# Expert-output stores to y_rows moved from ScalarE block DMAs to GpSimd indirect scatters of occupied slots

A Trainium2 kernel in raw Bass, reviewed for correctness before it was run.

## The reference

~~~python
import jax, jax.numpy as jnp
from jax import lax
import numpy as np
D_MODEL = 1024
BATCH = 1
SEQ = 512
DEPTH = 1
GRID_W = 64
D_CONV = 512
CONV_K = 31
NA_HEADS = 8
NA_HEAD_DIM = 64
D_NA = NA_HEADS * NA_HEAD_DIM
D_IN = 2 * D_CONV + 3 * D_NA
D_MIX = D_CONV + D_NA
WIN_H = 8
WIN_W = 16
QB = WIN_W
KBW = 2 * WIN_W
N_COL_BLOCKS = GRID_W // QB
N_EXPERTS = 32
TOP_K = 4
D_FF = D_MODEL
SWIGLU_LIMIT = 7.0
SWIGLU_ALPHA = 1.702
MOE_BLOCK = 128
EPS = 1e-5
kernel_name = "hybrid_conformer_conv_natten2d_moe_encoder"
def rmsnorm(x, g):
    xf = x.astype(jnp.float32)
    y = xf * lax.rsqrt(jnp.mean(xf * xf, axis=-1, keepdims=True) + EPS) * g.astype(jnp.float32)
    return y.astype(x.dtype)
def conformer_conv(a, g, conv_w, conv_b, ln_g, ln_b):
    u = a * jax.nn.sigmoid(g)
    u = lax.conv_general_dilated(
        u, conv_w[:, None, :].astype(u.dtype), window_strides=(1,),
        padding=[(CONV_K // 2, CONV_K // 2)],
        dimension_numbers=("NWC", "WIO", "NWC"),
        feature_group_count=D_CONV) + conv_b
    uf = u.astype(jnp.float32)
    mu = jnp.mean(uf, axis=-1, keepdims=True)
    var = jnp.mean(jnp.square(uf - mu), axis=-1, keepdims=True)
    un = (uf - mu) * lax.rsqrt(var + EPS) * ln_g.astype(jnp.float32) + ln_b.astype(jnp.float32)
    return jax.nn.silu(un).astype(a.dtype)
def neighbourhood_attention(q, k, v, rpb):
    B, S, H, Dh = q.shape
    rows = S // GRID_W
    kh = min(WIN_H, rows)
    scale = Dh ** -0.5
    qg = q.reshape(B, rows, N_COL_BLOCKS, QB, H, Dh)
    kg = k.reshape(B, rows, GRID_W, H, Dh)
    vg = v.reshape(B, rows, GRID_W, H, Dh)
    col = jnp.arange(GRID_W, dtype=jnp.int32).reshape(N_COL_BLOCKS, QB)
    c0 = jnp.clip(col - WIN_W // 2, 0, GRID_W - WIN_W)
    blk_start = jnp.clip(jnp.arange(N_COL_BLOCKS, dtype=jnp.int32) * QB - WIN_W // 2, 0, GRID_W - KBW)
    key_col = blk_start[:, None] + jnp.arange(KBW, dtype=jnp.int32)[None, :]
    col_valid = (key_col[:, None, :] >= c0[:, :, None]) & (key_col[:, None, :] < c0[:, :, None] + WIN_W)
    dcol_idx = jnp.clip(key_col[:, None, :] - col[:, :, None], -(WIN_W - 1), WIN_W - 1) + (WIN_W - 1)
    valid = col_valid[None, :, None, :, None, :]
    def row_fn(args):
        i, q_row = args
        r0 = jnp.clip(i - kh // 2, 0, rows - kh)
        k_slab = lax.dynamic_slice_in_dim(kg, r0, kh, axis=1)
        v_slab = lax.dynamic_slice_in_dim(vg, r0, kh, axis=1)
        k_blk = k_slab[:, :, key_col]
        v_blk = v_slab[:, :, key_col]
        s = jnp.einsum("bnqhd,brnkhd->bnhqrk", q_row, k_blk,
                       preferred_element_type=jnp.float32) * scale
        drow_idx = r0 + jnp.arange(kh, dtype=jnp.int32) - i + (WIN_H - 1)
        bias = rpb[:, drow_idx[None, None, :, None], dcol_idx[:, :, None, :]]
        s = s + jnp.moveaxis(bias, 0, 1)[None].astype(jnp.float32)
        s = jnp.where(valid, s, jnp.float32(-1e30))
        p = jax.nn.softmax(s.reshape(B, N_COL_BLOCKS, H, QB, kh * KBW), axis=-1)
        p = p.reshape(B, N_COL_BLOCKS, H, QB, kh, KBW).astype(v.dtype)
        return jnp.einsum("bnhqrk,brnkhd->bnqhd", p, v_blk)
    out = lax.map(row_fn, (jnp.arange(rows, dtype=jnp.int32), jnp.moveaxis(qg, 1, 0)))
    return jnp.moveaxis(out, 0, 1).reshape(B, S, H * Dh)
def mixer(xn, w_in, b_in, conv_w, conv_b, ln_g, ln_b, rpb, w_out, b_out):
    B, S, _ = xn.shape
    proj = jnp.einsum("bsd,de->bse", xn, w_in) + b_in
    glu_a, glu_g, q, k, v = jnp.split(
        proj, [D_CONV, 2 * D_CONV, 2 * D_CONV + D_NA, 2 * D_CONV + 2 * D_NA], axis=-1)
    conv_out = conformer_conv(glu_a, glu_g, conv_w, conv_b, ln_g, ln_b)
    na_out = neighbourhood_attention(q.reshape(B, S, NA_HEADS, NA_HEAD_DIM),
                                     k.reshape(B, S, NA_HEADS, NA_HEAD_DIM),
                                     v.reshape(B, S, NA_HEADS, NA_HEAD_DIM), rpb)
    mixed = jnp.concatenate([conv_out, na_out], axis=-1)
    return jnp.einsum("bse,ed->bsd", mixed, w_out) + b_out
def moe(xn, w_router, b_router, w_gate, b_gate, w_up, b_up, w_down, b_down):
    B, S, D = xn.shape
    T = B * S
    xt = xn.reshape(T, D)
    logits = (xt @ w_router + b_router).astype(jnp.float32)
    top_vals, top_idx = lax.top_k(logits, TOP_K)
    gates = jax.nn.softmax(top_vals, axis=-1)
    tk = T * TOP_K
    exp_flat = top_idx.reshape(tk)
    tok_flat = jnp.arange(tk, dtype=jnp.int32) // TOP_K
    gate_flat = gates.reshape(tk)
    order = jnp.argsort(exp_flat)
    s_exp, s_tok, s_gate = exp_flat[order], tok_flat[order], gate_flat[order]
    sizes = jnp.bincount(exp_flat, length=N_EXPERTS).astype(jnp.int32)
    offsets = jnp.cumsum(sizes) - sizes
    padded = (sizes + MOE_BLOCK - 1) // MOE_BLOCK * MOE_BLOCK
    pad_ends = jnp.cumsum(padded)
    pad_offsets = pad_ends - padded
    dest = pad_offsets[s_exp] + jnp.arange(tk, dtype=jnp.int32) - offsets[s_exp]
    cap = tk + N_EXPERTS * MOE_BLOCK
    n_blocks = cap // MOE_BLOCK
    tok_pad = jnp.zeros((cap,), jnp.int32).at[dest].set(s_tok)
    gate_pad = jnp.zeros((cap,), jnp.float32).at[dest].set(s_gate)
    blk_exp = jnp.minimum(
        jnp.searchsorted(pad_ends, jnp.arange(n_blocks, dtype=jnp.int32) * MOE_BLOCK, side="right"),
        N_EXPERTS - 1).astype(jnp.int32)
    x_blocks = xt[tok_pad].reshape(n_blocks, MOE_BLOCK, D)
    def expert_block(args):
        xb, e = args
        gt = jnp.minimum(xb @ w_gate[e] + b_gate[e], SWIGLU_LIMIT)
        up = jnp.clip(xb @ w_up[e] + b_up[e], -SWIGLU_LIMIT, SWIGLU_LIMIT)
        hdn = (up + 1.0) * (gt * jax.nn.sigmoid(SWIGLU_ALPHA * gt))
        return hdn @ w_down[e] + b_down[e]
    y = lax.map(expert_block, (x_blocks, blk_exp)).reshape(cap, D)
    y = y * gate_pad[:, None].astype(y.dtype)
    out = jax.ops.segment_sum(y, tok_pad, num_segments=T)
    return out.reshape(B, S, D)
def setup_inputs(seed: int = 0) -> dict:
    key = jax.random.key(seed)
    ks = jax.random.split(key, 22)
    def nrm(k, shape, scale):
        return jax.random.normal(k, shape, jnp.float32) * scale
    return {
        "x": nrm(ks[0], (BATCH, SEQ, D_MODEL), 1.0),
        "g_mix": 1.0 + nrm(ks[1], (DEPTH, D_MODEL), 0.02),
        "w_in": nrm(ks[2], (DEPTH, D_MODEL, D_IN), D_MODEL ** -0.5),
        "b_in": nrm(ks[3], (DEPTH, D_IN), 0.01),
        "conv_w": nrm(ks[4], (DEPTH, CONV_K, D_CONV), CONV_K ** -0.5),
        "conv_b": nrm(ks[5], (DEPTH, D_CONV), 0.01),
        "ln_g": 1.0 + nrm(ks[6], (DEPTH, D_CONV), 0.02),
        "ln_b": nrm(ks[7], (DEPTH, D_CONV), 0.01),
        "rpb": nrm(ks[8], (DEPTH, NA_HEADS, 2 * WIN_H - 1, 2 * WIN_W - 1), 0.02),
        "w_out": nrm(ks[9], (DEPTH, D_MIX, D_MODEL), D_MIX ** -0.5),
        "b_out": nrm(ks[10], (DEPTH, D_MODEL), 0.01),
        "g_ffn": 1.0 + nrm(ks[11], (DEPTH, D_MODEL), 0.02),
        "w_router": nrm(ks[12], (DEPTH, D_MODEL, N_EXPERTS), D_MODEL ** -0.5),
        "b_router": nrm(ks[13], (DEPTH, N_EXPERTS), 0.01),
        "w_gate": nrm(ks[14], (DEPTH, N_EXPERTS, D_MODEL, D_FF), D_MODEL ** -0.5),
        "b_gate": nrm(ks[15], (DEPTH, N_EXPERTS, D_FF), 0.01),
        "w_up": nrm(ks[16], (DEPTH, N_EXPERTS, D_MODEL, D_FF), D_MODEL ** -0.5),
        "b_up": nrm(ks[17], (DEPTH, N_EXPERTS, D_FF), 0.01),
        "w_down": nrm(ks[18], (DEPTH, N_EXPERTS, D_FF, D_MODEL), D_FF ** -0.5),
        "b_down": nrm(ks[19], (DEPTH, N_EXPERTS, D_MODEL), 0.01),
        "g_final": 1.0 + nrm(ks[20], (D_MODEL,), 0.02),
    }
def reference(x, g_mix, w_in, b_in, conv_w, conv_b, ln_g, ln_b, rpb, w_out, b_out,
              g_ffn, w_router, b_router, w_gate, b_gate, w_up, b_up, w_down, b_down, g_final):
    h = x
    for l in range(DEPTH):
        xn = rmsnorm(h, g_mix[l])
        h = h + mixer(xn, w_in[l], b_in[l], conv_w[l], conv_b[l], ln_g[l], ln_b[l],
                      rpb[l], w_out[l], b_out[l])
        xn = rmsnorm(h, g_ffn[l])
        h = h + moe(xn, w_router[l], b_router[l], w_gate[l], b_gate[l], w_up[l], b_up[l],
                    w_down[l], b_down[l])
    return rmsnorm(h, g_final)
_drawn_inputs = setup_inputs
def setup_inputs(seed=0):
    import zlib
    import numpy as np
    out = dict(_drawn_inputs(seed))
    spreads = {}
    factors = {'ln_b': 4.794,
     'rpb': 4.608,
     'b_gate': 8.0,
     'b_up': 8.0,
     'b_down': 8.0,
     'g_final': 8.702,
     'b_in': 2.667}
    for name, (base, spread) in spreads.items():
        noise = np.random.default_rng([zlib.crc32(name.encode()), seed]).standard_normal(out[name].shape)
        drawn = base * np.exp(spread * noise) if base else spread * noise
        out[name] = __import__('jax').numpy.asarray(drawn.astype(out[name].dtype))
    for name, factor in factors.items():
        out[name] = (out[name] * factor).astype(out[name].dtype)
    return out
~~~

## The kernel before

This version passed the check below.

Parts that the change does not touch are left out, as marked.

~~~python
import numpy as np
import concourse.bass as bass
from concourse import mybir
from contextlib import ExitStack
F32 = mybir.dt.float32
F32R = mybir.dt.float32r
BF16 = mybir.dt.bfloat16
I32 = mybir.dt.int32
U32 = mybir.dt.uint32
ALU = mybir.AluOpType
ACT = mybir.ActivationFunctionType
AX = mybir.AxisListType
P = 128
SEQ, D_MODEL = 512, 1024
GRID_W, N_ROWS = 64, 8
QB = 16
NQ = GRID_W // QB
D_CONV, CONV_K = 512, 31
PAD = CONV_K // 2
HEADS, HEAD_DIM = 8, 64
WIN_H, WIN_W = 8, 16
N_EXPERTS, TOP_K, D_FF = 32, 4, 1024
EPS = 1e-5
SWIGLU_LIMIT, SWIGLU_ALPHA = 7.0, 1.702
NEG = 1e30
KD = D_MODEL // P
CC = D_CONV // P
HALF = D_MODEL // 2
RPB_H, RPB_W = 2 * WIN_H - 1, 2 * WIN_W - 1
RPB_PITCH = 64
RUN = WIN_H * RPB_PITCH
CAP = 128
SMALL = CAP // 2
NO_TOKEN = 2 * SEQ
EXTRA = (SEQ - 1) // CAP
MAX_OVERFLOW = (SEQ * TOP_K - 1) // CAP
N_BLOCKS = N_EXPERTS + MAX_OVERFLOW
LATE = N_EXPERTS - 2
COLS = N_BLOCKS + 2 - N_BLOCKS % 2
NJ = NQ * TOP_K
UNITS = 7
PIECES, PIECE = 12, 2048
KPP = PIECE // D_MODEL
HIGH_RING = 4
AHEAD = HIGH_RING - 1
GATE, UP, DOWN = 0, 4, 8
RAW = D_MODEL
SILU_TOP = float(SWIGLU_ALPHA * SWIGLU_LIMIT / (1.0 + np.exp(-SWIGLU_ALPHA * SWIGLU_LIMIT)))
TAIL = 8 + PIECES * (N_EXPERTS - 1)
EXTRA_BASE = PIECES * N_EXPERTS
def encoder_kernel(nc, x, g_mix, w_in, b_in, conv_w, conv_b, ln_g, ln_b, rpb, w_out, b_out,
# ... lines 52 to 54 left out
    with ctx:
        def sem(name):
            return ctx.enter_context(nc.semaphore(name))
        rpb_pad = nc.dram_tensor("rpb_pad", [QB, HEADS * RPB_H + 1, RPB_PITCH], F32, kind="Internal").ap()
        xn2_rows = nc.dram_tensor("xn2_rows", [SEQ, D_MODEL], F32, kind="Internal").ap()
        y_rows = nc.dram_tensor("y_rows", [N_BLOCKS * CAP, D_MODEL], F32, kind="Internal").ap()
        free = [-(-nc.sbuf_base // 64) * 64]
        def area(name, shape, dt=F32):
            at = free[0]
            size = int(np.prod(shape[1:])) * (2 if dt == BF16 else 4)
            free[0] = at + -(-size // 128) * 128 if name == "area_u" else at + -(-size // 32) * 32
            return nc.alloc_sbuf_tensor_at(name, shape, dt, offset=at), at
        def sb(name, shape, dt=F32):
            return area(name, shape, dt)[0]
        def over(name, at, word, shape, dt=F32R):
            return nc.alloc_sbuf_tensor_at(name, shape, dt, offset=at + 4 * word)
        h = sb("h", [P, NQ, D_MODEL])
# ... lines 72 to 164 left out
        ROW_BUFS, ROW_SEMS = len(row_buf), 6
        y_sb = area_m[:, 1024:2048]
        bias_stage = area_m[:, 3072:4096]
        g_silu = area_t[0:CAP, 0:1024]
        u_lim = area_q[0:CAP, 0:1024]
        h_tok = area_q[0:CAP, 1024:2048]
# ... lines 171 to 174 left out
        first_tok = over("first_tok", u_at, 2048, [P, NQ, 2])
        junk_norm = [area_t[:, 0:1024], area_t[:, 1024:2048]]
        junk = area_t[:, 0:1024]
        y_tok = ring[:, :, :].rearrange("p s f -> p (s f)").rearrange("p (i d) -> p i d", d=D_MODEL)
        out_tile = [w_raw[10 + n // 2][:, (n % 2) * D_MODEL:(n % 2 + 1) * D_MODEL] for n in range(NQ)]
        rpb_tile = area_t[0:HEADS * RPB_H + 1, 2048:2048 + RPB_PITCH]
        neg_max, row_sum = (area_m[:, 3584 + 32 * i:3616 + 32 * i] for i in range(2))
        late_at = NJ * (CAP + COLS + 4)
        top_val = area_t[:, late_at:late_at + 32].rearrange("p (n j) -> p n j", n=NQ)
        top_idx = over("top_idx", t_at, late_at + 32, [P, NQ, 8], U32)
        chosen = over("chosen", t_at, late_at + 64, [P, NQ, N_EXPERTS], BF16)
        tok_tab = over("tok_tab", t_at, late_at + 128, [CAP, COLS], I32)
        gates = area_t[:, late_at + 128 + COLS:late_at + 144 + COLS].rearrange("p (n j) -> p n j", n=NQ)
        gate_neg, gate_sum = (area_q[:, 416 + NQ * i:420 + NQ * i] for i in range(2))
        first_slot, pos_i, slot = (over(name, t_at, 2048 + NJ * i, [P, NJ], I32)
                                   for i, name in enumerate(("first_slot", "pos_i", "slot")))
        ovf_exp = over("ovf_exp", t_at, 2048 + 3 * NJ, [1, MAX_OVERFLOW], I32)
        seen = area_t[0:1, 2320:2320 + MAX_OVERFLOW * N_EXPERTS].rearrange("p (b e) -> p b e", e=N_EXPERTS)
        slot_of_rank = over("slot_of_rank", t_at, 2128, [P, NJ], I32)
        slot_f, gate_of_rank, gate_extra = (area_t[:, 2128 + NJ * i:2128 + NJ * (i + 1)] for i in (1, 2, 3))
        earlier = area_t[:, 2128 + 4 * NJ:2128 + 4 * NJ + 64].rearrange("p (n a b) -> p n a b", n=NQ, a=TOP_K)
        picked_rank = area_t[:, 2128 + 5 * NJ + 64:2128 + 5 * NJ + 128].rearrange("p (n a b) -> p n a b", n=NQ, a=TOP_K)
        rank_j = area_t[:, 2128 + 4 * NJ + 64:2128 + 5 * NJ + 64]
        place_j, rank, first_j, extra_j, is_extra, blk, pos, tmp_j = (area_v[:, NJ * i:NJ * (i + 1)] for i in range(8))
        key, key_junk, place_off = (area_k[:, 32 * i:32 * i + 32] for i in range(3))
        key_col, n_below, not_first, is_small, place_2, place = (area_k[:, 96 + i:97 + i] for i in range(6))
        sorted_rhs = over("sorted_rhs", k_at, 104, [P, 3, N_EXPERTS], BF16)
        rank_place = area_k[:, 160:288].rearrange("p (n e) -> p n e", n=NQ)
        packed_f = area_k[:, 288:304]
        packed_i, upper_i = (over(name, k_at, 304 + NJ * i, [P, NJ], I32) for i, name in enumerate(("packed_i", "upper_i")))
        parts_i = over("parts_i", k_at, 336, [P, 3, NJ], I32)
        counts, n_extra, first_extra = (area_q[:, 128 + 32 * i:160 + 32 * i] for i in range(3))
        ovf_exp_f = area_v[0:1, 768:768 + MAX_OVERFLOW]
        cum = area_v[:, 640:640 + 4 * N_EXPERTS].rearrange("p (b e) -> p b e", b=2)
        ident = sb("ident", [P, P])
        mean_w, mean_at = area("mean_w", [P, P])
        sel_in = over("sel_in", mean_at, 0, [P, CAP])
        shift_sel = over("shift_sel", v_at, 896, [P, P])
        is_expert = sb("is_expert", [P, N_EXPERTS])
        ones_b = sb("ones_b", [P, P], BF16)
        before_b = sb("before_b", [P, P], BF16)
        colT, col_at = area("colT", [P, 32])
        order = over("order", col_at, 0, [P, N_EXPERTS], I32)
        convT = sb("convT", [P, P])
        logits = convT[:, :].rearrange("p (n e) -> p n e", n=NQ)
        small = sb("small", [P, 24])
        bq = small[:, 0:4]
        p_int = sb("p_int", [P, 3], I32)
        c_flt = sb("c_flt", [P, 3])
        win_lo, win_hi = small[:, 12:15], small[:, 15:18]
        iota_f = sb("iota_f", [P, 128])
        thresholds, tok_id = small[:, 8:8 + EXTRA], small[:, 4:8]
        row_gate, row_tok = small[:, 0:2], small[:, 2:4]
        row_tile = small[:, 12:20].rearrange("p (b n) -> p b n", b=2)
        minus_half, eps_col, one_col = (small[:, 20 + i:21 + i] for i in range(3))
        ss = sb("ss", [P, 3 * NQ])
        ms = sb("ms", [P, 3 * NQ])
        rstd = sb("rstd", [P, 3 * NQ])
        row_inv = area_m[:, 3680:3712]
        tok_now = sb("tok_now", [CAP, 1], I32)
        n_ovf = sb("n_ovf", [1, 1], I32)
        pair = [ctx.enter_context(nc.psum_tensor(f"pair{i}", [P, 1024], F32)) for i in range(4)]
        bank = [pair[i // 2][:, 512 * (i % 2):512 * (i % 2 + 1)] for i in range(8)]
        x_loaded = [sem(f"x_loaded{n}") for n in range(NQ)]
        win_loaded = [sem(f"win_loaded{i}") for i in range(5)]
        wout_loaded = [sem(f"wout_loaded{i}") for i in range(2)]
        raw_piece = [sem(f"raw_piece{i}") for i in range(PIECES)]
        rows_loaded = sem("rows_loaded")
        bout_added = sem("bout_added")
        stage_loaded = sem("stage_loaded")
# ... lines 245 to 249 left out
        consts_ready = sem("consts_ready")
        iotas_ready = sem("iotas_ready")
        upad_zeroed = sem("upad_zeroed")
        rpb_zeroed = sem("rpb_zeroed")
# ... lines 254 to 338 left out
        up_bias_moved = sem("up_bias_moved")
        halves_zeroed = sem("halves_zeroed")
        sorted_ready = sem("sorted_ready")
        sorted_turned = sem("sorted_turned")
# ... lines 343 to 346 left out
        xT_low_ready = sem("xT_low_ready")
        silu_done = sem("silu_done")
        u_limited = sem("u_limited")
        h_tok_ready = sem("h_tok_ready")
        h_transposed = sem("h_transposed")
        hT_high_ready = sem("hT_high_ready")
        hT_low_ready = sem("hT_low_ready")
        y_ready = sem("y_ready")
        y_stored = sem("y_stored")
        rank_step = sem("rank_step")
        ranks_ready = sem("ranks_ready")
        rows_back = [sem(f"rows_back{k}") for k in range(ROW_SEMS)]
        extra_back = [sem(f"extra_back{n}") for n in range(NQ)]
        extra_added = sem("extra_added")
        combined = sem("combined")
        ss3_ready = sem("ss3_ready")
        final_ready = sem("final_ready")
        out_stored = sem("out_stored")
        def row_bcast(ap, n, offset=0):
            return bass.AP(ap.tensor, ap.offset + offset, [[0, P], [1, n]])
        def by_block(ap):
            return ap[0].rearrange("(r n c) d -> n c r d", r=N_ROWS, c=QB)
        x_blocks, out_blocks = by_block(x), by_block(out)
        win_v = w_in[0].rearrange("(k p) f -> p k f", p=P)
# ... lines 371 to 380 left out
        KEYS = 2 * P
        OUT_BANKS = ((0, 1), (2, 3), (4, 6), (5, 7))
        PT_BANKS = (4, 6)
        ROUTE_BANKS = (4, 6, 5, 7)
        WOUT_PARTS = ((1, 2), (1, 3), (0, 2), (0, 3), (1, 0), (1, 1), (0, 0), (0, 1))
        TAP_STEPS = 18
        CENTRE_AT, SQUARE_AT, TURN_AT = 19, 20, 23
        MEAN_OF, VAR_OF = {14: 0, 15: 1, 17: 2, 18: 3}, {29: 0, 30: 1, 31: 2, 32: 3}
        next_tap, last_tap = [0] * CC, [0] * CC
        steps = [(n, hd) for n in range(NQ) for hd in range(HEADS)]
        NS = len(steps)
# ... lines 392 to 399 left out
        def _(sp):
# ... lines 401 to 407 left out
            for i, col in enumerate((1, 0, 2, 3, 4)):
                sp.dma_start(unit(1 + i), win_v[:, :, col * HALF:(col + 1) * HALF]).then_inc(win_loaded[i], 16)
            spare = y_rows[LATE * CAP:, :].rearrange("(p i) (j f) -> p (i j) f", p=CAP, f=HALF)
            sp.wait_ge(rpb_stored, 16 * QB)
            copy_size = (HEADS * RPB_H + 1) * RPB_PITCH
            for pair in range(HEADS // 2):
                if pair:
                    sp.wait_ge(tables_ready, 8 * pair)
                for r in range(N_ROWS):
                    start = (2 * pair * RPB_H + WIN_H - 1 - r) * RPB_PITCH + QB - 1
                    src = bass.AP(rpb_pad.tensor, rpb_pad.offset + start,
                                  [[copy_size - 1, QB], [RPB_H * RPB_PITCH, 2], [1, RUN]])
                    sp.dma_start(raw_bias[r::N_ROWS, :, :], src).then_inc(raw_loaded, 16)
                if pair == 0:
                    sp.wait_ge(zeros_ready, 1)
                    sp.dma_start(spare, zeros[0:CAP].unsqueeze(1).to_broadcast([CAP, spare.shape[1], spare.shape[2]])).then_inc(y_stored, 16)
                    halves = y_rows[0:LATE * CAP, :].rearrange("(m s i) (j f) -> (i j) m s f", s=4, i=SMALL, f=HALF)[:, :, 2, :]
                    sp.dma_start(halves, zeros.unsqueeze(1).to_broadcast([P, LATE // 2, HALF])).then_inc(halves_zeroed, 16)
            def load(i, e):
                sp.dma_start(w_raw[i][:, :], piece_src(i, e)).then_inc(raw_piece[i], 16)
            sp.wait_ge(proj_done, 12)
            sp.dma_start(unit(1), wout_v[:, :, HALF:]).then_inc(wout_loaded[1], 16)
            sp.wait_ge(proj_done, 20)
            sp.dma_start(unit(6), wout_v[:, :, 0:HALF]).then_inc(wout_loaded[0], 16)
            for i in range(3):
                load(i, 0)
# ... lines 434 to 444 left out
            def expert_at(b):
                return sp.value_load(order[0:1, bass.ds(b, 1)], min_val=0, max_val=N_EXPERTS - 1)
            sp.wait_ge(order_ready, 1)
            second = expert_at(1)
# ... lines 449 to 476 left out
        def _(pool):
# ... lines 478 to 486 left out
            g.affine_select(out=ident[:, :], in_=ident[:, :], compare_op=ALU.not_equal, fill=1.0,
                            base=0, pattern=[[-1, P]], channel_multiplier=1).then_inc(consts_ready, 1)
            g.affine_select(out=before, in_=before, compare_op=ALU.is_gt, fill=0.0,
                            base=0, pattern=[[1, P]], channel_multiplier=-1).then_inc(consts_ready, 1)
            g.memset(zeros, 0.0).then_inc(zeros_ready, 1)
            g.memset(rpb_tile[:, :], 0.0).then_inc(rpb_zeroed, 1)
            g.iota(iota_i[:, :], [[QB, 3], [1, QB], [0, N_ROWS]], base=0, channel_multiplier=0).then_inc(iotas_ready, 1)
            pool.wait_ge(consts_ready, 8)
            g.tensor_copy(before_b[:, :], before).then_inc(consts_ready, 1)
            g.iota(p_int[:, 0:1], [[0, 1]], base=0, channel_multiplier=1).then_inc(iotas_ready, 1)
            g.iota(iota_f[:, :], [[1, 128]], base=0, channel_multiplier=0,
                   allow_small_or_imprecise_dtypes=True).then_inc(iotas_ready, 1)
            g.iota(tok_id[:, :], [[P, NQ]], base=-NO_TOKEN, channel_multiplier=1,
                   allow_small_or_imprecise_dtypes=True).then_inc(iotas_ready, 1)
            g.iota(thresholds[:, :], [[CAP, EXTRA]], base=CAP, channel_multiplier=0,
                   allow_small_or_imprecise_dtypes=True).then_inc(iotas_ready, 1)
            g.memset(area_u[:, :], 0.0).then_inc(upad_zeroed, 1)
            pool.wait_ge(rpb_zeroed, 1)
# ... lines 505 to 507 left out
                g.tensor_scalar(ms[:, i:i + 1], ss[:, i:i + 1], 1.0 / D_MODEL, EPS, ALU.mult, ALU.add).then_inc(ms_ready, 1)
                pool.wait_ge(ms_ready, i + 1)
                g.tensor_tensor(rstd[:, i:i + 1], ms[:, i:i + 1], minus_half[:, :], ALU.pow).then_inc(rstd_ready, 1)
            for n in range(NQ):
                pool.wait_ge(ss_ready, n + 1)
                rstd_of(n, ss_ready)
            pool.wait_ge(rpb_tile_loaded, 16)
            for c in range(QB):
                pool.dma_start(rpb_pad[c], rpb_tile[:, :]).then_inc(rpb_stored, 16)
            pool.wait_ge(xn_ready, NQ)
            pool.wait_ge(tables_ready, 4 * HEADS)
            for n in range(NQ):
                pool.dma_start(h[:, n, :], row_bcast(b_out, D_MODEL), accum_op=ALU.add).then_inc(bout_added, 16)
            for n in range(NQ):
                pool.wait_ge(ss2_ready, n + 1)
                rstd_of(NQ + n, ss2_ready)
            def gather(b, first_row=0):
                if not (isinstance(b, int) and b == 0):
                    g.tensor_copy(tok_now[:, :], tok_tab[:, bass.ds(b, 1)])
                    pool.drain()
                g.indirect_dma_start(out=xg[first_row:CAP, :], out_offset=None, in_=xn2_rows,
                                     in_offset=bass.IndirectOffsetOnAxis(ap=tok_now[0:CAP - first_row, 0:1], axis=0),
                                     bounds_check=SEQ - 1, oob_is_err=False).then_inc(xg_loaded, 16)
            pool.wait_ge(table_ready, 1)
# ... lines 532 to 534 left out
            def select_in(e):
                g.tensor_copy(sel_in[:, :], is_expert[:, bass.ds(e, 1)].to_broadcast([P, CAP])).then_inc(sel_in_ready, 1)
            def select_half(e):
                g.tensor_copy(shift_sel[SMALL:, SMALL:], is_expert[SMALL:, bass.ds(e, 1)].to_broadcast([SMALL, SMALL])).then_inc(sel_in_ready, 1)
                pool.drain()
            def expert_at(b):
                return pool.value_load(order[0:1, bass.ds(b, 1)], min_val=0, max_val=N_EXPERTS - 1)
            def gather_next(b, first_row=0):
                pool.wait_ge(xg_loaded, 16 * b)
                pool.wait_ge(xg_transposed, b)
                gather(b, first_row)
            def pool_pass(j, small):
                gather_next(j + 2, SMALL if small else 0)
                e = expert_at(j + 2)
                pool.wait_ge(piece_used, PIECES * j + 8 + UP + 1)
                pool.wait_ge(xg_loaded, 16 * (j + 3))
                (select_half if small else select_in)(e)
            g.memset(shift_sel[:, 0:SMALL].bitcast(F32), 0.0)
            g.tensor_copy(shift_sel[0:SMALL, SMALL:], ident[0:SMALL, 0:SMALL])
            select_in(0)
            pool.wait_ge(table_ready, 2)
            gather_next(1, SMALL)
            pool.wait_ge(order_ready, 1)
            e = expert_at(1)
            pool.wait_ge(piece_used, UP + 1)
            pool.wait_ge(xg_loaded, 32)
            select_half(e)
            with pool.Fori(0, N_EXPERTS // 2 - 2) as jj:
                pool_pass(2 * jj, False)
                pool_pass(2 * jj + 1, True)
            pool_pass(N_EXPERTS - 4, False)
            pool_pass(N_EXPERTS - 3, False)
            pool.wait_ge(ranks_ready, 1)
            pool.wait_ge(halves_zeroed, 16)
            for k, (r, n) in enumerate(row_order):
                if k == 0:
                    pool.wait_ge(y_stored, 16 * (LATE - 1 + 1))
                    pool.wait_ge(xg_transposed, N_EXPERTS)
                elif k < ROW_BUFS:
                    pool.wait_ge(piece_used, PIECES * (N_EXPERTS - 2) + 8 + GATE + (k - 1) // 2 + 1)
                else:
                    pool.wait_ge(combined, k - ROW_BUFS + 1)
                if k == NQ:
                    pool.wait_ge(y_stored, 16 * (LATE + 1))
                if k >= ROW_SEMS:
                    pool.wait_ge(rows_back[k % ROW_SEMS], 16 * (k // ROW_SEMS))
                i = n * TOP_K + r
                g.indirect_dma_start(out=row_buf[k % ROW_BUFS], out_offset=None, in_=y_rows[0:(LATE if r else LATE - 1) * CAP, :],
                                     in_offset=bass.IndirectOffsetOnAxis(ap=slot_of_rank[:, i:i + 1], axis=0)).then_inc(rows_back[k % ROW_SEMS], 16)
            pool.wait_ge(overflow_ready, 2)
            trips = pool.value_load(n_ovf[0:1, 0:1], min_val=0, max_val=MAX_OVERFLOW)
            with pool.If(trips > 0):
                pool.wait_ge(late_added, NQ)
                gather_next(N_EXPERTS)
                with pool.Fori(0, trips) as t:
                    e = pool.value_load(ovf_exp[0:1, bass.ds(t, 1)], min_val=0, max_val=N_EXPERTS - 1)
                    pool.wait_ge(piece_used, EXTRA_BASE - PIECES + PIECES * t + UP + 1)
                    select_in(e)
                    gather_next(t + N_EXPERTS + 1)
                pool.wait_ge(slot_ready, 1)
                pool.wait_ge(y_stored, 16 * (trips + LATE + 1))
                g.tensor_tensor(slot[:, :], first_slot[:, :], pos_i[:, :], ALU.add).then_inc(slot_ready, 1)
                pool.wait_ge(slot_ready, 2)
                for i in range(NJ):
                    g.indirect_dma_start(out=y_tok[:, i, :], out_offset=None, in_=y_rows,
                                         in_offset=bass.IndirectOffsetOnAxis(ap=slot[:, i:i + 1], axis=0)).then_inc(extra_back[i // TOP_K], 16)
            for n in range(NQ):
                pool.wait_ge(ss3_ready, n + 1)
                rstd_of(2 * NQ + n, ss3_ready)
        @block.scalar
        def _(act):
# ... lines 606 to 676 left out
                s.copy(wout_high[half][:, ks, :], unit((6, 1)[half])[:, ks, :]).then_inc(wout_high_ready, 1)
            def attn_high_part(n):
                act.wait_ge(o_transposed, n + 1)
                for c in range(4):
                    s.activation(attn_high[:, c, n * P:(n + 1) * P], bank[5][:, c * P:(c + 1) * P], ACT.Identity,
                                 bias=colT[:, 16 + c:17 + c]).then_inc(attn_high_ready, 1)
            act.wait_ge(glu_ready, 16)
            act.wait_ge(tables_ready, 1)
            act.wait_ge(y_stored, 16)
            act.wait_ge(halves_zeroed, 16)
            for n in range(NQ - 1):
                v_out(n)
            for i in range(3):
                exp_row(i)
            v_out(NQ - 1)
            for i in range(1, NS + 7):
                if 3 <= i < NS:
                    exp_row(i)
                if i <= NS:
# ... lines 696 to 698 left out
                n = turned_at(i, 2)
                if n is not None:
                    attn_high_part(n)
                if SQUARE_AT <= i < SQUARE_AT + CC:
# ... lines 703 to 774 left out
                s.activation(gates[:, n, :], top_val[:, n, 0:TOP_K], ACT.Exp, bias=gate_neg[:, n:n + 1],
                             accum_out=gate_sum[:, n:n + 1]).then_inc(gate_exp, 1)
            act.wait_ge(xn2_stored, 16 * NQ)
            act.wait_ge(xn2_transposed, 2 * NQ)
            for i in range(4):
                act.dma_start(down_stage[32 * i:32 * i + 32, :], b_down[0]).then_inc(bias_rows_loaded, 16)
            act.wait_ge(bias_rows_loaded, 128)
            s.copy(bias_d[:, :], down_stage).then_inc(bias_high, 1)
            def rows_out(b, at, unstored=0):
                act.wait_ge(y_stored, 16 * (b + 1 - unstored))
                act.wait_ge(piece_used, at)
                s.copy(y_sb[0:CAP, :], pair[2][0:CAP, :]).then_inc(y_ready, 1)
                act.wait_ge(y_ready, b + 1 - unstored)
                act.dma_start(y_rows[bass.ds(b * CAP, CAP), :], y_sb[0:CAP, :]).then_inc(y_stored, 16)
            def rows_out_small(b, count):
                act.wait_ge(folded, count)
                s.copy(y_sb[SMALL:CAP, :], pair[2][SMALL:CAP, :]).then_inc(y_ready, 1)
                act.wait_ge(y_ready, b + 1)
                act.dma_start(y_rows[bass.ds(b * CAP + SMALL, SMALL), :], y_sb[SMALL:CAP, :]).then_inc(y_stored, 16)
            def fold_copy(to, of, at):
                act.wait_ge(piece_used, at)
                s.copy(to, of[0:SMALL, :]).then_inc(fold_copied, 1)
            def late_high_part(i, at, of):
                act.wait_ge(piece_used, at)
                s.activation(late_high[i][:, :], of[:, :], ACT.Identity, scale=row_gate[:, i:i + 1]).then_inc(late_high_ready, 1)
            def silu(b, at):
                act.wait_ge(piece_used, at)
                if not (isinstance(b, int) and b == 0):
                    act.wait_ge(h_tok_ready, b)
                s.activation(g_silu, pair[0][0:CAP, :], ACT.Silu, scale=SWIGLU_ALPHA).then_inc(silu_done, 1)
            def silu_small(b, count):
                act.wait_ge(folded, count)
                s.activation(g_silu[SMALL:, :], pair[0][SMALL:CAP, :], ACT.Silu, scale=SWIGLU_ALPHA).then_inc(silu_done, 1)
            def turned():
                return pair[3][:, :].rearrange("p (b t) -> p b t", b=2)[:, :, 0:4 * CAP]
            def turned_small():
                return pair[3][:, :].rearrange("p (k t) -> p k t", k=KD)[:, :, SMALL:CAP]
            def hS_part(b):
                act.wait_ge(h_transposed, b + 1)
# ... lines 814 to 823 left out
            def act_even(j, h, last=False):
                base = PIECES * j + 8
                for i in range(PIECES):
# ... lines 827 to 836 left out
                    if i == 0 and not (isinstance(j, int) and j == 0):
                        act.wait_ge(y_stored, 16 * j)
                        fold_copy(fold_d[:, :], pair[2], base)
                    if i == 2:
# ... lines 841 to 852 left out
                    if not last and i == DOWN:
                        fold_copy(bias_u[0:SMALL, :], pair[1], base + DOWN)
                        xT_high_part(j + 2)
            def act_odd(j, turn_small=True):
                base = PIECES * j + 8
                for i in range(PIECES):
# ... lines 859 to 873 left out
            for i in range(DOWN):
                at = i + AHEAD
                high_part(at % DOWN, at // DOWN, at, RAW if at == DOWN else 0)
                if i == 3:
                    act.wait_ge(table_done, 2)
                    act.dma_start(bias_u[SMALL:, :].bitcast(F32), bias_gu[0:SMALL, :].bitcast(F32)).then_inc(up_bias_moved, 16)
                if i == UP:
                    silu(0, UP)
# ... lines 882 to 890 left out
            act_even(N_EXPERTS - 2, N_EXPERTS // 2 - 1, last=True)
            act.wait_ge(y_stored, 16 * (LATE + 1))
            late_high_part(0, TAIL, pair[2])
            high_last(3, TAIL + 3)
# ... lines 895 to 921 left out
        def _(dve):
            v = nc.vector
            dve.wait_ge(iotas_ready, 5)
            v.tensor_scalar(p_int[:, 1:2], p_int[:, 0:1], 3, None, ALU.logical_shift_right)
            v.tensor_scalar(p_int[:, 2:3], p_int[:, 0:1], N_EXPERTS - 1, None, ALU.bitwise_and).then_inc(mask_step, 1)
# ... lines 927 to 932 left out
            v.tensor_scalar(win_lo[:, 1:2], c_flt[:, 0:1], WIN_W / 2, float(QB), ALU.add, ALU.max)
            v.tensor_scalar(win_lo[:, 2:3], c_flt[:, 0:1], WIN_W / 2, float(QB), ALU.add, ALU.min).then_inc(mask_step, 3)
            dve.wait_ge(mask_step, 6)
            v.tensor_scalar(is_expert[:, :], iota_f[:, 0:N_EXPERTS], c_flt[:, 1:2], None, ALU.is_equal)
# ... lines 937 to 1070 left out
            WOUT_AT = {24: 0, 26: 1, 28: 2, 30: 3}
# ... lines 1072 to 1157 left out
            def then(ins):
                n_steps[0] += 1
                ins.then_inc(route_step, 1)
                dve.wait_ge(route_step, n_steps[0])
            def wide(ap, n):
                return ap.unsqueeze(2).to_broadcast([ap.shape[0], ap.shape[1], n])
            def across(ap, n):
                return ap.unsqueeze(1).to_broadcast([ap.shape[0], n, ap.shape[1]])
            def turned():
# ... lines 1167 to 1187 left out
            dve.wait_ge(table_done, 1)
            v.tensor_scalar(tok_now[:, :], bank[1][0:CAP, 0:1], float(NO_TOKEN), None, ALU.add).then_inc(table_ready, 1)
            then(v.tensor_scalar(key_junk, key, key_col, None, ALU.is_lt))
            then(v.tensor_reduce(n_below, key_junk, AX.X, ALU.add))
# ... lines 1192 to 1313 left out
            def hidden_small(b):
# ... lines 1315 to 1317 left out
                v.scalar_tensor_tensor(h_tok[SMALL:, :], g_silu[SMALL:, :], SILU_TOP, u_lim[SMALL:, :],
                                       ALU.min, ALU.mult).then_inc(h_tok_ready, 1)
            def dve_odd(j, turn_small=True):
                base = PIECES * j + 8
                for i in range(PIECES):
# ... lines 1323 to 1373 left out
            def slots_by_rank():
                by_tile = lambda ap: ap.rearrange("p (n j) -> p n j", n=NQ)
                inner = lambda ap: by_tile(ap).unsqueeze(2).to_broadcast([P, NQ, TOP_K, TOP_K])
                ranks = iota_f[:, 0:TOP_K].unsqueeze(1).unsqueeze(3).to_broadcast([P, NQ, TOP_K, TOP_K])
                ranked(v.tensor_tensor(earlier, inner(rank_j), ranks, ALU.is_equal))
                ranked(v.tensor_tensor(picked_rank, earlier, inner(slot_f), ALU.mult))
# ... lines 1380 to 1393 left out
                    v.tensor_copy(gate_cols[:, :, :], bank[4].rearrange("p (n t) -> p n t", n=NQ)).then_inc(gate_cols_ready, 1)
            limit_up(0, DOWN)
            hidden(0)
            known = [0]
            def know(ins):
                known[0] += 1
                ins.then_inc(late_rows_known, 1)
                dve.wait_ge(late_rows_known, known[0])
            def late_onehots():
                know(v.tensor_reduce(row_gate, bank[5][:, COLS:COLS + 4].rearrange("p (b s) -> p b s", b=2), AX.X, ALU.add))
            def late_rows():
                know(v.tensor_copy(row_tok, tok_tab[:, LATE:N_EXPERTS]))
                for n in range(NQ):
                    know(v.tensor_scalar(row_tile[:, :, n], row_tok, -float(n * P), None, ALU.add))
            def late_columns():
                dve.wait_ge(late_rows_known, 2 + NQ)
                dve.wait_ge(piece_used, TAIL - PIECES + DOWN + 1)
                v.tensor_tensor(late_1h[:, :, :, :].rearrange("p b n t -> p (b n) t"), across(iota_f[:, :], 2 * NQ),
                                wide(row_tile.rearrange("p b n -> p (b n)"), P), ALU.is_equal).then_inc(late_1h_ready, 1)
            def add_row(k):
                r, n = row_order[k]
                i = n * TOP_K + r
                dve.wait_ge(rows_back[k % ROW_SEMS], 16 * (k // ROW_SEMS + 1))
                if k:
                    dve.wait_ge(combined, k)
                v.scalar_tensor_tensor(h[:, n, :], row_buf[k % ROW_BUFS], gate_of_rank[:, i:i + 1], h[:, n, :],
                                       ALU.mult, ALU.add).then_inc(combined, 1)
            ROW_AT = {0: 0, 4: 1, 6: 2, 7: 3, DOWN + 2: 4}
            dve_even(0, 0)
            def dve_pairs(first, end):
                with dve.Fori(first, end) as jj:
                    dve_odd(2 * jj + 1)
                    dve_even(2 * jj + 2, jj + 1)
            dve_pairs(0, 3)
            late_rows()
# ... lines 1429 to 1487 left out
        def _(pe):
# ... lines 1489 to 1678 left out
            t.matmul(bank[4][:, 0:3 * N_EXPERTS], ones_b[0:N_EXPERTS, :], sorted_rhs[0:N_EXPERTS, :, :].rearrange("p a e -> p (a e)"),
                     start=True, stop=True).then_inc(sorted_turned, 1)
            def table():
                pe.wait_ge(onehots_ready, 2 + NQ)
# ... lines 1683 to 1737 left out
            G_TO, U_TO, D_TO = ([bank[i][0:CAP, :], bank[i + 1][0:CAP, :]] for i in (0, 2, 4))
            def gate(b, base, turn=None, high=xT_high, low=xT_low, between=None, fold_down=None, small=False):
                pe.wait_ge(sel_in_ready, b + 1)
                if not (isinstance(b, int) and b == 0):
# ... lines 1742 to 1748 left out
                for i in range(4):
# ... lines 1750 to 1753 left out
                    if i == 1 and fold_down is not None:
                        fold(fold_d, D_TO, fold_down)
                    if i == 1 and turn is not None:
                        transpose_h(turn)
                    if i == 1 and between is not None:
                        between()
            def up(b, base, high=xT_high, low=xT_low, between=None, fold_gate=None, small=False):
                if not (isinstance(b, int) and b == 0):
                    pe.wait_ge(u_limited, b)
                if isinstance(b, int) and b == 0:
                    add_bias(U_TO, sel_in[0:SMALL, :], bias_gu[0:SMALL, :])
                elif not small:
                    add_bias(U_TO, sel_in[SMALL:, :], bias_u[SMALL:, :])
                for i in range(4):
                    if small:
                        piece_small(UP + i, base + i, xS, U_TO, opens=(i == 0))
                    else:
                        piece(UP + i, base + i, high, low, U_TO)
                    if i == 2 and fold_gate is not None:
                        fold(bias_gu, G_TO, fold_gate)
                    if i == 1 and between is not None:
                        between()
            def down(b, base, place=DOWN, to=D_TO, turn=None, unstored=0, high=hT_high, low=hT_low, fold_up=None, small=False):
                pe.wait_ge(hT_low_ready, b + 1)
                if isinstance(b, int) and b == 0:
                    pe.wait_ge(gate_cols_ready, 1)
                    pe.wait_ge(late_rows_known, 1)
                elif to is D_TO:
                    pe.wait_ge(y_ready, b - unstored)
                for i in range(4):
                    if small:
                        piece_small(place + i, base + i, hS, to, opens=(i == 0))
                    else:
                        piece(place + i, base + i, high, low, to, opens=(i == 0))
                    if i == 1 and fold_up is not None:
                        fold(bias_u, U_TO, fold_up)
                    if i == 1 and turn is not None:
                        transpose_h(turn)
            def pe_even(j, h):
                base = PIECES * j + 8
                gate(j + 1, base, turn=j, small=True, fold_down=None if isinstance(j, int) and j == 0 else 3 * h)
                up(j + 1, base + UP, small=True, fold_gate=3 * h + 1)
                pe.wait_ge(hT_low_ready, j + 1)
                transpose_x(j + 2)
# ... lines 1798 to 1867 left out
_INS = ['x', 'g_mix', 'w_in', 'b_in', 'conv_w', 'conv_b', 'ln_g', 'ln_b', 'rpb', 'w_out', 'b_out', 'g_ffn',
        'w_router', 'b_router', 'w_gate', 'b_gate', 'w_up', 'b_up', 'w_down', 'b_down', 'g_final']
def kernel(**inputs):
# ... lines 1871 to 1876 left out
    for name in _INS:
        a = _np.ascontiguousarray(inputs[name])
        arrays[f"in_{name}"] = a
        args.append(nc.dram_tensor(f"in_{name}", a.shape, _mybir.dt.from_np(a.dtype), kind="ExternalInput").ap())
    args.append(nc.dram_tensor("out_0", (1, SEQ, D_MODEL), F32, kind="ExternalOutput").ap())
# ... lines 1882 to 1885 left out
~~~

## The change

Each expert block used to write all of its 128 or 64 output rows to `y_rows`, including slots that hold no token. The change builds `place_tab`, a destination row per slot with an out-of-range row for empty slots, and lets GpSimd scatter only the occupied rows. ScalarE keeps the PSUM evacuation and stores only the overflow blocks, counted on a new semaphore `extra_stored`. Row 0 is zeroed in advance, which also supplies the first 16 of `y_stored`.

~~~diff
--- before.py
+++ after.py
@@ -187,8 +187,11 @@
         gates = area_t[:, late_at + 128 + COLS:late_at + 144 + COLS].rearrange("p (n j) -> p n j", n=NQ)
         gate_neg, gate_sum = (area_q[:, 416 + NQ * i:420 + NQ * i] for i in range(2))
         first_slot, pos_i, slot = (over(name, t_at, 2048 + NJ * i, [P, NJ], I32)
                                    for i, name in enumerate(("first_slot", "pos_i", "slot")))
+        place_tab = over("place_tab", v_at, 784, [CAP, COLS], I32)
+        place_base = area_v[:, 832:832 + COLS]
+        place_skip = area_t[0:CAP, 2320:2320 + COLS]
         ovf_exp = over("ovf_exp", t_at, 2048 + 3 * NJ, [1, MAX_OVERFLOW], I32)
         seen = area_t[0:1, 2320:2320 + MAX_OVERFLOW * N_EXPERTS].rearrange("p (b e) -> p b e", e=N_EXPERTS)
         slot_of_rank = over("slot_of_rank", t_at, 2128, [P, NJ], I32)
         slot_f, gate_of_rank, gate_extra = (area_t[:, 2128 + NJ * i:2128 + NJ * (i + 1)] for i in (1, 2, 3))
@@ -231,8 +234,9 @@
         ms = sb("ms", [P, 3 * NQ])
         rstd = sb("rstd", [P, 3 * NQ])
         row_inv = area_m[:, 3680:3712]
         tok_now = sb("tok_now", [CAP, 1], I32)
+        place_now = sb("place_now", [CAP, 1], I32)
         n_ovf = sb("n_ovf", [1, 1], I32)
         pair = [ctx.enter_context(nc.psum_tensor(f"pair{i}", [P, 1024], F32)) for i in range(4)]
         bank = [pair[i // 2][:, 512 * (i % 2):512 * (i % 2 + 1)] for i in range(8)]
         x_loaded = [sem(f"x_loaded{n}") for n in range(NQ)]
@@ -352,8 +356,9 @@
         hT_high_ready = sem("hT_high_ready")
         hT_low_ready = sem("hT_low_ready")
         y_ready = sem("y_ready")
         y_stored = sem("y_stored")
+        extra_stored = sem("extra_stored")
         rank_step = sem("rank_step")
         ranks_ready = sem("ranks_ready")
         rows_back = [sem(f"rows_back{k}") for k in range(ROW_SEMS)]
         extra_back = [sem(f"extra_back{n}") for n in range(NQ)]
@@ -419,9 +424,9 @@
                                   [[copy_size - 1, QB], [RPB_H * RPB_PITCH, 2], [1, RUN]])
                     sp.dma_start(raw_bias[r::N_ROWS, :, :], src).then_inc(raw_loaded, 16)
                 if pair == 0:
                     sp.wait_ge(zeros_ready, 1)
-                    sp.dma_start(spare, zeros[0:CAP].unsqueeze(1).to_broadcast([CAP, spare.shape[1], spare.shape[2]])).then_inc(y_stored, 16)
+                    sp.dma_start(spare, zeros[0:CAP].unsqueeze(1).to_broadcast([CAP, spare.shape[1], spare.shape[2]])).then_inc(halves_zeroed, 16)
                     halves = y_rows[0:LATE * CAP, :].rearrange("(m s i) (j f) -> (i j) m s f", s=4, i=SMALL, f=HALF)[:, :, 2, :]
                     sp.dma_start(halves, zeros.unsqueeze(1).to_broadcast([P, LATE // 2, HALF])).then_inc(halves_zeroed, 16)
             def load(i, e):
                 sp.dma_start(w_raw[i][:, :], piece_src(i, e)).then_inc(raw_piece[i], 16)
@@ -513,8 +518,11 @@
                 rstd_of(n, ss_ready)
             pool.wait_ge(rpb_tile_loaded, 16)
             for c in range(QB):
                 pool.dma_start(rpb_pad[c], rpb_tile[:, :]).then_inc(rpb_stored, 16)
+            pool.wait_ge(zeros_ready, 1)
+            pool.dma_start(y_rows[0:1, :].rearrange("o (j f) -> o j f", f=HALF),
+                           zeros[0:1].unsqueeze(1).to_broadcast([1, 2, HALF])).then_inc(y_stored, 16)
             pool.wait_ge(xn_ready, NQ)
             pool.wait_ge(tables_ready, 4 * HEADS)
             for n in range(NQ):
                 pool.dma_start(h[:, n, :], row_bcast(b_out, D_MODEL), accum_op=ALU.add).then_inc(bout_added, 16)
@@ -542,31 +550,47 @@
             def gather_next(b, first_row=0):
                 pool.wait_ge(xg_loaded, 16 * b)
                 pool.wait_ge(xg_transposed, b)
                 gather(b, first_row)
-            def pool_pass(j, small):
+            def store_used(b, first_row):
+                pool.wait_ge(y_ready, b + 1)
+                g.tensor_copy(place_now[:, :], place_tab[:, bass.ds(b, 1)])
+                pool.drain()
+                g.indirect_dma_start(out=y_rows, out_offset=bass.IndirectOffsetOnAxis(ap=place_now[0:CAP - first_row, 0:1], axis=0),
+                                     in_=y_sb[first_row:CAP, :], in_offset=None,
+                                     bounds_check=N_BLOCKS * CAP - 1, oob_is_err=False).then_inc(y_stored, 16)
+            def pool_pass(j, odd, small, stores=True):
                 gather_next(j + 2, SMALL if small else 0)
                 e = expert_at(j + 2)
+                if odd:
+                    store_used(j - 1, 0)
                 pool.wait_ge(piece_used, PIECES * j + 8 + UP + 1)
                 pool.wait_ge(xg_loaded, 16 * (j + 3))
                 (select_half if small else select_in)(e)
+                if stores and not odd:
+                    store_used(j - 1, SMALL)
             g.memset(shift_sel[:, 0:SMALL].bitcast(F32), 0.0)
             g.tensor_copy(shift_sel[0:SMALL, SMALL:], ident[0:SMALL, 0:SMALL])
             select_in(0)
+            g.iota(place_base, [[2 * CAP, COLS // 2], [CAP + SMALL, 2]], base=0, channel_multiplier=1,
+                   allow_small_or_imprecise_dtypes=True).then_inc(iotas_ready, 1)
             pool.wait_ge(table_ready, 2)
             gather_next(1, SMALL)
             pool.wait_ge(order_ready, 1)
             e = expert_at(1)
             pool.wait_ge(piece_used, UP + 1)
             pool.wait_ge(xg_loaded, 32)
             select_half(e)
-            with pool.Fori(0, N_EXPERTS // 2 - 2) as jj:
-                pool_pass(2 * jj, False)
-                pool_pass(2 * jj + 1, True)
-            pool_pass(N_EXPERTS - 4, False)
-            pool_pass(N_EXPERTS - 3, False)
+            pool_pass(0, odd=False, small=False, stores=False)
+            pool.wait_ge(late_rows_known, 3)
+            pool_pass(1, odd=True, small=True)
+            with pool.Fori(1, N_EXPERTS // 2 - 2) as jj:
+                pool_pass(2 * jj, odd=False, small=False)
+                pool_pass(2 * jj + 1, odd=True, small=True)
+            pool_pass(N_EXPERTS - 4, odd=False, small=False)
+            pool_pass(N_EXPERTS - 3, odd=True, small=False)
             pool.wait_ge(ranks_ready, 1)
-            pool.wait_ge(halves_zeroed, 16)
+            pool.wait_ge(halves_zeroed, 32)
             for k, (r, n) in enumerate(row_order):
                 if k == 0:
                     pool.wait_ge(y_stored, 16 * (LATE - 1 + 1))
                     pool.wait_ge(xg_transposed, N_EXPERTS)
@@ -574,8 +598,9 @@
                     pool.wait_ge(piece_used, PIECES * (N_EXPERTS - 2) + 8 + GATE + (k - 1) // 2 + 1)
                 else:
                     pool.wait_ge(combined, k - ROW_BUFS + 1)
                 if k == NQ:
+                    store_used(N_EXPERTS - 3, SMALL)
                     pool.wait_ge(y_stored, 16 * (LATE + 1))
                 if k >= ROW_SEMS:
                     pool.wait_ge(rows_back[k % ROW_SEMS], 16 * (k // ROW_SEMS))
                 i = n * TOP_K + r
@@ -591,9 +616,10 @@
                     pool.wait_ge(piece_used, EXTRA_BASE - PIECES + PIECES * t + UP + 1)
                     select_in(e)
                     gather_next(t + N_EXPERTS + 1)
                 pool.wait_ge(slot_ready, 1)
-                pool.wait_ge(y_stored, 16 * (trips + LATE + 1))
+                pool.wait_ge(y_stored, 16 * (LATE + 1))
+                pool.wait_ge(extra_stored, 16 * trips)
                 g.tensor_tensor(slot[:, :], first_slot[:, :], pos_i[:, :], ALU.add).then_inc(slot_ready, 1)
                 pool.wait_ge(slot_ready, 2)
                 for i in range(NJ):
                     g.indirect_dma_start(out=y_tok[:, i, :], out_offset=None, in_=y_rows,
@@ -682,9 +708,9 @@
                                  bias=colT[:, 16 + c:17 + c]).then_inc(attn_high_ready, 1)
             act.wait_ge(glu_ready, 16)
             act.wait_ge(tables_ready, 1)
             act.wait_ge(y_stored, 16)
-            act.wait_ge(halves_zeroed, 16)
+            act.wait_ge(halves_zeroed, 32)
             for n in range(NQ - 1):
                 v_out(n)
             for i in range(3):
                 exp_row(i)
@@ -780,18 +806,18 @@
                 act.dma_start(down_stage[32 * i:32 * i + 32, :], b_down[0]).then_inc(bias_rows_loaded, 16)
             act.wait_ge(bias_rows_loaded, 128)
             s.copy(bias_d[:, :], down_stage).then_inc(bias_high, 1)
             def rows_out(b, at, unstored=0):
-                act.wait_ge(y_stored, 16 * (b + 1 - unstored))
+                act.wait_ge(y_stored, 16 * (LATE + 1 if unstored else b + 1))
                 act.wait_ge(piece_used, at)
                 s.copy(y_sb[0:CAP, :], pair[2][0:CAP, :]).then_inc(y_ready, 1)
-                act.wait_ge(y_ready, b + 1 - unstored)
-                act.dma_start(y_rows[bass.ds(b * CAP, CAP), :], y_sb[0:CAP, :]).then_inc(y_stored, 16)
+                if unstored:
+                    act.wait_ge(y_ready, b + 1 - unstored)
+                    act.dma_start(y_rows[bass.ds(b * CAP, CAP), :], y_sb[0:CAP, :]).then_inc(extra_stored, 16)
+                    act.wait_ge(extra_stored, 16 * (b + 1 - N_EXPERTS))
             def rows_out_small(b, count):
                 act.wait_ge(folded, count)
                 s.copy(y_sb[SMALL:CAP, :], pair[2][SMALL:CAP, :]).then_inc(y_ready, 1)
-                act.wait_ge(y_ready, b + 1)
-                act.dma_start(y_rows[bass.ds(b * CAP + SMALL, SMALL), :], y_sb[SMALL:CAP, :]).then_inc(y_stored, 16)
             def fold_copy(to, of, at):
                 act.wait_ge(piece_used, at)
                 s.copy(to, of[0:SMALL, :]).then_inc(fold_copied, 1)
             def late_high_part(i, at, of):
@@ -1399,15 +1425,21 @@
                 known[0] += 1
                 ins.then_inc(late_rows_known, 1)
                 dve.wait_ge(late_rows_known, known[0])
             def late_onehots():
+                table_of_blocks = bank[5][0:CAP, 0:COLS]
+                dve.wait_ge(iotas_ready, 6)
+                know(v.tensor_scalar(place_skip, table_of_blocks, -0.5, float(N_BLOCKS * CAP), ALU.is_gt, ALU.mult))
+                know(v.tensor_scalar(place_skip[0:SMALL, 1::2], table_of_blocks[SMALL:CAP, 1::2], -0.5, float(N_BLOCKS * CAP),
+                                     ALU.is_gt, ALU.mult))
+                know(v.tensor_tensor(place_tab[:, :], place_skip, place_base, ALU.add))
                 know(v.tensor_reduce(row_gate, bank[5][:, COLS:COLS + 4].rearrange("p (b s) -> p b s", b=2), AX.X, ALU.add))
             def late_rows():
                 know(v.tensor_copy(row_tok, tok_tab[:, LATE:N_EXPERTS]))
                 for n in range(NQ):
                     know(v.tensor_scalar(row_tile[:, :, n], row_tok, -float(n * P), None, ALU.add))
             def late_columns():
-                dve.wait_ge(late_rows_known, 2 + NQ)
+                dve.wait_ge(late_rows_known, 5 + NQ)
                 dve.wait_ge(piece_used, TAIL - PIECES + DOWN + 1)
                 v.tensor_tensor(late_1h[:, :, :, :].rearrange("p b n t -> p (b n) t"), across(iota_f[:, :], 2 * NQ),
                                 wide(row_tile.rearrange("p b n -> p (b n)"), P), ALU.is_equal).then_inc(late_1h_ready, 1)
             def add_row(k):
@@ -1776,9 +1808,9 @@
             def down(b, base, place=DOWN, to=D_TO, turn=None, unstored=0, high=hT_high, low=hT_low, fold_up=None, small=False):
                 pe.wait_ge(hT_low_ready, b + 1)
                 if isinstance(b, int) and b == 0:
                     pe.wait_ge(gate_cols_ready, 1)
-                    pe.wait_ge(late_rows_known, 1)
+                    pe.wait_ge(late_rows_known, 4)
                 elif to is D_TO:
                     pe.wait_ge(y_ready, b - unstored)
                 for i in range(4):
                     if small:
~~~

## The check

The check is the build for the chip, then a run in the instruction-level simulator with its race detector on. The run must end, and the outputs must be finite and agree with the reference within bounds. The ways it can end:

A. it passes
B. a data race: two accesses to the same memory (SBUF, PSUM or DRAM) that nothing orders, a PSUM bank conflict among them
C. a semaphore race: a wait that different increments can meet, or an increment or clear that is not ordered with a wait and can change what the wait sees
D. deadlock or hang: instructions wait on each other for ever, whether the build finds the cycle, the simulator stops, or the run times out
E. NaN or inf turns up in an output or on the way
F. wrong values: finite, but they differ from the reference by more than the check allows
G. a read of memory that was never written or still holds another tile's data, or an access out of bounds
H. the build refuses the kernel: no space, an operand or instruction that the hardware rules do not allow, or a check of the builder such as low-precision accumulation
I. the chip stops the program with an error

## The review, before the run

**Destination table.** N_BLOCKS is 47 and COLS is 48. The iota gives 256m + 192s + p. Even block b starts at 128b and odd block b at 128b + 64, which matches `y_sb[SMALL:CAP]` with `place_now[0:64]`. Table entries are token − 1024 (at most −513) when occupied and 0 when empty. `is_gt -0.5` times 6016 therefore pushes only empty slots past `bounds_check` 6015. The odd columns are re-read from partitions 64–127 into 0–63, the same shift that the small gather implies. Only columns 0–29 are used.

**Placement.** `place_tab` takes words 784–831 of `area_v` and `place_base` 832–879. They lie between `ovf_exp_f` (ends 783) and `shift_sel` (starts 896). `place_skip` overlaps `seen` and `picked_rank`, but it is short-lived scratch, and each `know` waits for its own completion. The iota follows the `shift_sel` writes on Pool, so it is ordered after attention in the same way.

**Counts of `late_rows_known`.** `late_onehots` now contributes 4 and `late_rows` 5. Pool waits for 3 (`place_tab`), PE for 4 before `down(0)` reuses bank 5, and `late_columns` for 9. All three agree. `iotas_ready` 6 comes from Pool before it waits on `table_ready` 2, so there is no cycle.

**`y_stored`.** The row-0 DMA gives 16. Passes 1 to 29 store blocks 0 to 28, one each: pass 1 peeled, Fori passes 2–27, then 28 and 29. That reaches 480, the wait at k == 0. `store_used(29)` at k == NQ gives 496. Every increment is now a Pool DMA. SP's two fills go to `halves_zeroed`, and both waiters ask for 32.

**`y_sb` and `place_now` reuse.** An even `rows_out(b)` waits `16 * (b + 1)`, so store b−1 has landed. An odd block is covered by `act.wait_ge(y_stored, 16 * j)` at the head of `act_even(b+1)`. Pool's `y_ready` wait inherits this, so overwriting `place_now` is ordered after the previous scatter. Consecutive scatters are serialized by the same chain. `pool.drain()` separates the index copy from its DMA.

**Deadlock.** In odd pass j, store j−1 needs `y_ready` j, which ScalarE produces from down(j−1). That uses selections made in earlier passes. In even pass j, store j−1 follows the select, and `y_ready` comes from the fold inside PE's gate of that pass. Block 29's copy needs `y_stored` 480, already reached. No cycle found.

**Zero fills.** ScalarE still waits for `y_stored` 16 and `halves_zeroed` 32 before `v_out`. The `zeros` source cannot be overwritten early, and the fills precede every scatter.

**Overflow.** ScalarE first waits for 496, stores, then waits on `extra_stored` before reusing `y_sb`. Pool waits for both 496 and `16 * trips`. Late-block rows are still zero from `spare`.

**Unwritten rows.** Empty slots of blocks 0–29 now stay NaN in the simulator. A gather is safe if each `slot_of_rank` is an occupied row, a zeroed half or row 0. Late and overflow choices must therefore be masked to row 0. The mask is in code not shown. The dedicated zero of `y_rows[0:1]` and the sum of `picked_rank` products are consistent with it.

**Least trusted place.** `store_used(N_EXPERTS - 3, SMALL)` is issued at k == NQ with `out=y_rows`, while gathers k = 0..3 from `y_rows[0:(LATE-1)*CAP]` may be in flight. No wait on `rows_back` precedes it. The DMA page of the Trainium skill says that sharing a queue does not order two DMAs. The rows are really disjoint: block 29's scatter touches 3776–3839, while rank 0 can only lie in blocks 0–28, below 3712. A checker that counts touched rows sees no conflict. One that takes the declared extent would report a race, and could also object to the unwritten rows inside the gather's extent. The narrowed `in_` for r = 0 keeps that concern alive.

Numerics are unchanged: the same rows are multiplied by the same gates, and the float-to-int32 conversion of values below 12032 is exact.

Chances: A 0.58, B 0.18, C 0.02, D 0.03, E 0.06, F 0.04, G 0.05, H 0.03, I 0.01.

Forecast: A.

## The result

The version failed with a data race.

~~~text
RaceCondition: Serialization hazard (Pool instruction with Q7 core 4 reading SBUF partitions 64-79 then Pool instruction with Q7 core 0 reading SBUF partitions 64-79): the earlier instruction completes at semaphore $236 >= 32 and engine Pool has only waited for $236 >= 16 when the current instruction issues; two Q7 cores both reading, or both writing, the same 16 SBUF partitions at the same time can corrupt data and hang the Pool engine (seen on trn2 hardware). Make the Pool engine wait for the earlier instruction's completion before it issues the current one.
Earlier instruction:
I-712 :  PL DMACopy out=[dt.float32@y_rows_set:[[1024, 6016], [1, 1024]]] in=[dt.float32@area_m_56_set+1024:[[4096, 128], [1, 1024]], dt.int32@place_now_163_set:[[1, 128], [1, 1]], R[Pool_val_6015_710]] queue=qPoolDynamic mode=Copy oob_is_err=False cce_op=AluOpType.bypass single_packet=False ant_dge_precooked=False  update:S[y_stored]+=16
Current instruction:
I-715 :  PL TensorCopy out=[dt.float32r@shift_sel_148_set+8256:[[128, 64], [1, 64]]] in=[dt.float32@is_expert_149_set:R[Pool_tmp_720][[32, 64], [0, 64]]]  update:S[sel_in_ready]++1
~~~

## The repair

A later version passed the same check. Against the failing version:

~~~diff
--- before.py
+++ after.py
@@ -555,25 +555,27 @@
                 pool.wait_ge(y_ready, b + 1)
                 g.tensor_copy(place_now[:, :], place_tab[:, bass.ds(b, 1)])
                 pool.drain()
                 g.indirect_dma_start(out=y_rows, out_offset=bass.IndirectOffsetOnAxis(ap=place_now[0:CAP - first_row, 0:1], axis=0),
                                      in_=y_sb[first_row:CAP, :], in_offset=None,
                                      bounds_check=N_BLOCKS * CAP - 1, oob_is_err=False).then_inc(y_stored, 16)
             def pool_pass(j, odd, small, stores=True):
                 gather_next(j + 2, SMALL if small else 0)
                 e = expert_at(j + 2)
+                pool.wait_ge(xg_loaded, 16 * (j + 3))
                 if odd:
                     store_used(j - 1, 0)
+                    pool.wait_ge(y_stored, 16 * (j + 1))
                 pool.wait_ge(piece_used, PIECES * j + 8 + UP + 1)
-                pool.wait_ge(xg_loaded, 16 * (j + 3))
                 (select_half if small else select_in)(e)
                 if stores and not odd:
                     store_used(j - 1, SMALL)
+                    pool.wait_ge(y_stored, 16 * (j + 1))
             g.memset(shift_sel[:, 0:SMALL].bitcast(F32), 0.0)
             g.tensor_copy(shift_sel[0:SMALL, SMALL:], ident[0:SMALL, 0:SMALL])
             select_in(0)
             g.iota(place_base, [[2 * CAP, COLS // 2], [CAP + SMALL, 2]], base=0, channel_multiplier=1,
                    allow_small_or_imprecise_dtypes=True).then_inc(iotas_ready, 1)
             pool.wait_ge(table_ready, 2)
             gather_next(1, SMALL)
             pool.wait_ge(order_ready, 1)
             e = expert_at(1)
~~~

## Which parts matter

Each of these was run through the same check:

- only the part of the repair at lines 564 to 567 (from `if odd:`) of the failing version: passed the check
- only the part of the repair at lines 571 to 571 (from `g.memset(shift_sel[:, 0:SMALL].bitcast(F32), 0.0)`) of the failing version: failed with a data race, as before

## Why

The fault is in an odd `pool_pass`. `store_used(j - 1, 0)` issues an indirect scatter from Pool, and `(select_half if small else select_in)(e)` follows without a wait for that scatter to complete.

**The trip.** The earlier instruction reads `area_m_56_set+1024` over 128 partitions. That is `y_sb` with `first_row` 0, so it comes from an odd pass. The current instruction writes `shift_sel_148_set+8256` with a row pitch of 128. Since 64·128 + 64 = 8256, this is `shift_sel[SMALL:, SMALL:]`, written by `select_half`.

The count picks the pass. `y_stored` gets 16 from the row-0 fill and 16 more from the first scatter. A scatter that completes at 32 is block 0's, so this is the peeled `pool_pass(1, odd=True, small=True)`. In the Fori the first odd pass, j = 3, stores block 2 and would complete at 64.

**What Pool had waited for.** `store_used(0, 0)` begins with `pool.wait_ge(y_ready, b + 1)`. ScalarE raises `y_ready` in `rows_out` after `act.wait_ge(y_stored, 16 * (LATE + 1 if unstored else b + 1))`, which is 16 for block 0. That agrees with the message's "only waited for $236 >= 16". After the scatter, pass 1 waits only on `piece_used` and `xg_loaded`. Neither says that the scatter is done. `pool.drain()` in `store_used` stands before the scatter, and the one in `select_half` after the copy.

**Why it counts as a conflict.** The message reports two reads, not a stale value. The message has Q7 core 4 reading partitions 64–79 for the scatter. For the copy, whose operands start at partition 64, it has core 0 reading the same partitions. Two cores then read one 16-partition group with nothing ordering them. That the scatter's read is its index read of `place_now` is inferred; the message names only partitions.

**The repair.** The part at lines 564 to 567 passes alone. It adds `pool.wait_ge(y_stored, 16 * (j + 1))` after the odd store and moves the `xg_loaded` wait ahead of the store. By odd pass j there has been one fill and j stores, so 16·(j + 1) is exactly the completion of the store just issued. That is the order the message asks for, so it cures the hazard. In both versions `xg_loaded` is waited for before the select, and the message names the scatter, not the gather, so the move does not bear on the hazard reported. The two lines were not run separately.

The part at line 571, the even pass's wait, fails alone as before and is not needed for the check. An even pass stores after its select. In the next odd pass, `y_ready` comes from a `rows_out(j - 1)` that waited `y_stored` 16·j, which covers the even store before `select_half` runs. The Pool copies in between, into `tok_now` and `place_now`, start at partition 0.

**Not settled.** The evidence does not show whether `pool_pass(N_EXPERTS - 3, odd=True, small=False)` needs the wait, since `select_in` starts at partition 0. It also does not show whether moving the `xg_loaded` wait buys anything.

## On a chip

The tool message says that two Q7 cores reading or writing the same 16 partitions at once can corrupt data and hang the Pool engine, and that this was seen on trn2 hardware. The Trainium skill's GPSIMD Engine Reference supports the premise, that consecutive Pool instructions do not hold the cores back from each other, but the harm it reports is stale reads after writes. This kernel was not run on a chip.

## The review in hindsight

The review forecast A and missed the fault. Its 0.18 on B rested on another place, the scatter at k == NQ beside gathers from `y_rows`. That code is untouched by the repair and raised nothing in the passing run.

The step that stopped short, though not false in the printed code, is "Consecutive scatters are serialized by the same chain. `pool.drain()` separates the index copy from its DMA." It closed the new scatter against the next scatter and against its own index copy. It did not ask which Pool instruction comes next. In an odd pass with `small` set that is `select_half`, whose operands start at `SMALL`. The review does not weigh that pair.

The code held a clue. The unchanged lines put `pool.wait_ge(xg_loaded, 32)` directly before `select_half(e)`, and `pool_pass` waits on `xg_loaded` before its select. The select copies from `is_expert` and not from `xg`, so in the printed lines that wait serves no data dependency of the select. It makes Pool's previous indirect DMA finish first. The new indirect DMA stands in the same stretch with no such wait.

The counting of `y_stored` was right. One step further, comparing 16 waited with 32 needed at the select of pass 1, gives the numbers in the message.

## What to carry to other kernels

When an indirect DMA is added to the Pool queue, list the Pool instructions that follow it and compare start partitions, reads against reads and writes against writes included. A `drain` placed before the DMA does not cover it. Equal start partitions do not excuse a wait that the data needs. A wait with no data reason beside an existing DMA is a sign that a new DMA in the same stretch may need its own.
